# A change to a kernel

A Trainium2 kernel in raw Bass. Each change is traced through the code before it is run; then its result is given, and at the end why.

## The inputs

From the reference program:

~~~python
D_MODEL = 1024
BATCH = 1
SEQ = 256
DEPTH = 2
GRID_W = 64
CTX_LEN = 256
HEAD_DIM = 64
N_SLOTS = D_MODEL // HEAD_DIM
CONV_CH = D_MODEL // 2
CONV_W = 3
NA_HEADS = N_SLOTS // 2
NA_ROWS = 8
NA_COLS = 16
SWA_HEADS = N_SLOTS // 2
SWA_KV_HEADS = max(1, SWA_HEADS // 4)
SWA_WINDOW = 128
BLOCK = 128
DIFF_HEADS = N_SLOTS // 4
D_FF = 256 * math.ceil(8 * D_MODEL / 3 / 256)
N_EXPERTS = 8
TOP_K = 2
D_FF_EXPERT = D_FF // 2
ROPE_THETA = 10000.0
EPS = 1e-6
NEG = -1e30
N_EVEN = (DEPTH + 1) // 2
N_ODD = DEPTH // 2
NA_W = NA_HEADS * HEAD_DIM
EV_Q = 3 * CONV_CH + NA_W
EV_KV = 2 * NA_W
EV_OUT = CONV_CH + NA_W
C_Q = SWA_HEADS * HEAD_DIM
C_KV = SWA_KV_HEADS * HEAD_DIM
D_QK = DIFF_HEADS * 2 * HEAD_DIM
D_V = DIFF_HEADS * 2 * HEAD_DIM
OD_Q = C_Q + D_QK
OD_KV = 2 * C_KV + D_QK + D_V
OD_OUT = C_Q + D_V
NORM_EPS = 1e-6
D_FF_2 = 2816
CONV_CH_2 = 1024
CONV_WIDTH = 31
SSM_D_INNER = 1024
SSM_HEAD_DIM = 64
SSM_HEADS = SSM_D_INNER // SSM_HEAD_DIM
SSM_GROUPS = 2
def setup_inputs(seed=0):
    out = dict(first_inputs(seed))
    for name, value in second_inputs(seed + 1).items():
        if name != "x":
            out[name + "_2"] = value
    return out
def setup_inputs(seed=0):
    import zlib
    import numpy as np
    out = dict(_drawn_inputs(seed))
    spreads = {}
    factors = {'ev_q_g': 8.0,
     'ev_k_g': 8.0,
     'ev_rpb': 8.0,
     'od_cq_g': 8.0,
     'od_ck_g': 8.0,
     'od_sink': 8.0,
     'od_dq_g': 6.592,
     'od_dk_g': 3.808,
     'od_lam_q1': 2.892,
     'od_lam_k2': 4.086,
     'od_subln_g': 3.364,
     'conv_dw_b_2': 2.708,
     'conv_ln_b_2': 5.211,
     'ssm_conv_b_2': 3.173}
    for name, (base, spread) in spreads.items():
        noise = np.random.default_rng([zlib.crc32(name.encode()), seed]).standard_normal(out[name].shape)
        drawn = base * np.exp(spread * noise) if base else spread * noise
        out[name] = jnp.asarray(drawn.astype(out[name].dtype))
    for name, factor in factors.items():
        out[name] = (out[name] * factor).astype(out[name].dtype)
    return out
~~~

## The kernel

This version passes the check below. Parts that the changes do not touch are left out, as marked.

~~~python
from contextlib import ExitStack
import concourse.bass as bass
from concourse import mybir
import numpy as np
F32 = mybir.dt.float32
F32R = mybir.dt.float32r
ACT = mybir.ActivationFunctionType
ALU = mybir.AluOpType
AX = mybir.AxisListType
P = 128
TOK = 256
NT = TOK // P
D = 1024
# ... lines 14 to 35 left out
def twice(count, ahead):
    if count.turn is None:
        return 2 * count.n + ahead
    return count.turn * (2 * count.per) + (2 * count.n + ahead)
# ... lines 40 to 51 left out
        self.eng, self.sem, self.plan, self.key, self.n = eng, sem, plan, key, 0
    def put(self, ins, name=None):
        ins.then_inc(self.sem, 1)
        self.n += 1
        for each in name if isinstance(name, tuple) else (name,):
            if each:
                self.plan["new"][each] = (self.key, self.n)
        return ins
# ... lines 60 to 62 left out
def constants():
# ... lines 64 to 66 left out
    after = (i[:, None] > i[None, :]) * 1.0
# ... lines 68 to 73 left out
    before = np.broadcast_to((e[None, :] < e[:, None]).reshape(1, -1) * 1.0, (P, EXPERTS * EXPERTS))
    iota = np.broadcast_to(np.arange(TOK + 1) * 1.0, (P, TOK + 1))
    base = np.concatenate([ident, upto, after, lat, ctx, before, pick, iota], 1)
# ... lines 77 to 81 left out
    band = np.where(np.abs(key - tok[..., None]) <= 128, 0.0, -1e30)
# ... lines 83 to 97 left out
def program(nc, a, out, plan):
# ... lines 99 to 102 left out
    def sem(name):
        if name not in sems:
            sems[name] = ctx.enter_context(nc.semaphore(name))
        return sems[name]
# ... lines 107 to 122 left out
    ident, upto, after = kb[:, 0:P], kb[:, P:2 * P], kb[:, 2 * P:3 * P]
    pick_lat, pick_ctx = kb[:, 3 * P:4 * P], kb[:, 4 * P:5 * P]
    before = kb[:, 5 * P:5 * P + 64]
# ... lines 126 to 165 left out
    R_O = region("o", pl=([P, NT, OW], F32), pc=([P, NT, OW - OQ], F32), sq=([P, NT, QK], F32),
                 gain=([P, 4, HD], F32), qT=([P, 8, TOK], F32), kT=([P, 6, 2 * TOK], F32),
                 band=([P, NT, TOK], F32R), rope=([P, 2, NT, HD], F32), one=([P, P], F32R),
# ... lines 169 to 175 left out
    R_M = region("m", hhi=([P, FT, TOK], F32R), hlo=([P, FT, TOK], F32R), xmhi=([P, NT, D], F32R),
# ... lines 177 to 185 left out
    psum = [ctx.enter_context(nc.psum_tensor(f"bank{i}", [P, N], F32)) for i in range(8)]
    G, U, O, T = psum[0:2], psum[2:4], psum[4:6], psum[6:8]
# ... lines 188 to 212 left out
    class Load:
        def __init__(self, eng):
            self.eng, self.r = eng, Count()
        def unit(self, src, kt, n):
            slot = self.r.n % RAWS
            if self.r.n >= RAWS:
                self.eng.wait_ge(sem("w_lo"), twice(self.r, 2 - 2 * RAWS))
            to = raw[slot][:, 0:3:2, 0:n] if kt == 2 else raw[slot][:, 0:kt, 0:n]
            self.eng.dma_start(to, src).then_inc(sem(f"raw_in{slot}"), 16)
            self.r.n += 1
        def after(self, name):
            if not plan["dry"]:
                key, n = old[name]
                self.eng.wait_ge(sem(f"{key}_done"), n)
# ... lines 227 to 229 left out
    class Split:
        def __init__(self, eng, high):
            self.eng, self.high = eng, high
            self.r = Count()
            self.used = Count()
            self.total = old.get("units", (0, 10 ** 6))[1]
            self.beside, self.steps, self.tiles_out = None, 0, 0
            self.shapes, self.until = {}, None
        def with_(self, beside):
            self.beside, self.steps = beside, 0
        def half(self, j):
# ... lines 241 to 247 left out
            if self.high:
# ... lines 249 to 253 left out
                if 2 * self.r.n + j >= 4:
                    self.eng.wait_ge(sem("w_used"), twice(self.r, j - 3))
                nc.scalar.activation(whole, part, ACT.Copy).then_inc(sem("w_hi"), 1)
            else:
                self.eng.wait_ge(sem("w_hi"), twice(self.r, j + 1))
                nc.vector.tensor_tensor(wlo[s][:, 0:rows, 0:n], part, whole.bitcast(F32), ALU.subtract)\
                    .then_inc(sem("w_lo"), 1)
        def step(self, between=None):
            ahead = self.until is None or self.r.n < self.until
            if ahead:
                self.half(0)
            self.used.n += 1
            if between:
                self.eng.wait_ge(sem("w_used"), twice(self.used, 0))
                between()
            if ahead:
                self.half(1)
                self.r.n += 1
            if self.beside:
                self.beside(self.steps)
                self.steps += 1
        def last(self, work):
            self.used.n += 1
            work(lambda: self.eng.wait_ge(sem("w_used"), twice(self.used, 0)))
        def late(self, j):
            self.half(j)
            if j == 1:
                self.r.n += 1
        def first(self):
            self.until = None
            for _ in range(2):
                self.half(0)
                self.half(1)
                self.r.n += 1
# ... lines 288 to 295 stand in the diff
                need = self.needs.pop((t, k0), None)
                if need:
                    need()
                tok = slice(t * P, t * P + P)
                for j, (b0, b1) in enumerate(((0, cut), (cut, kt))):
                    s = (2 * self.r.n + j) % 4
                    if t == 0:
                        self.eng.wait_ge(sem("w_lo"), twice(self.r, j + 1))
# ... lines 304 to 309 left out
                    if t == len(banks) - 1:
                        ins.then_inc(sem("w_used"), 1)
# ... lines 312 to 314 left out
        def unit(self, xh, xl, k0, kt, n, banks, start, stop):
            if (0, k0) in self.needs:
                return self.tile_by_tile(xh, xl, k0, kt, n, banks, start, stop)
            cut = 1 if kt == 2 else 2
            for j, (b0, b1) in enumerate(((0, cut), (cut, kt))):
                s = (2 * self.r.n + j) % 4
                self.eng.wait_ge(sem("w_lo"), twice(self.r, j + 1))
                need = self.needs.pop(k0 + b0, None)
# ... lines 323 to 328 stand in the diff
                        wk = k - b0
                        first = start and k == 0
                        last = stop and k == kt - 1
                        nc.tensor.matmul(bank[:, 0:n], xk_h, whi[s][:, wk, 0:n], start=first, stop=False)
# ... lines 333 to 337 left out
                ins.then_inc(sem("w_used"), 1)
            self.r.n += 1
        def tiles_apart(self, xh, xl, n, pairs, ready):
            for t in range(NT):
                ready(t)
                tok = slice(t * P, t * P + P)
                for u, banks in enumerate(pairs):
                    for j in range(2):
                        s = (2 * (self.r.n + u) + j) % 4
                        if t == 0:
                            self.eng.wait_ge(sem("w_lo"), twice(self.r, 2 * u + j + 1))
# ... lines 349 to 353 left out
                        if t == NT - 1:
                            ins.then_inc(sem("w_used"), 1)
# ... lines 356 to 459 left out
    class FfnAct(Ffn):
        def turned_hi(self, n, tile):
            def work():
# ... lines 463 to 473 left out
        def pair(self, n, former, tile, roots=None):
            def silu():
# ... lines 476 to 478 left out
                for t in range(NT):
                    ins = nc.scalar.activation(sg[:, t, 0:n], G[t][:, 0:n], ACT.Silu,
                                               scale=row_root(t) if self.raw else 1.0)
# ... lines 482 to 487 left out
        def down(self, f, post=None):
# ... lines 489 to 498 left out
    class FfnDve(Ffn):
        def turned_lo(self, n, tile):
            def work():
# ... lines 502 to 528 left out
        def down(self, f, post=None):
            ws = widths(f)
            last = len(spans(f // P)) - 1
            for c, banks in enumerate((O, U)):
                def half_of_y():
                    if post:
                        post(c, banks).then_inc(sem("y_done"), 1)
# ... lines 536 to 539 left out
                for n, _ in enumerate(spans(f // P)):
                    if post and c and n == last:
# ... lines 542 to 544 left out
                        def work(done):
# ... lines 546 to 549 left out
                        self.s.last(work)
# ... lines 551 to 555 left out
    def dense(side, post=None, roots=None):
# ... lines 557 to 561 left out
        else:
            side.pair(N, None, 0, roots=roots)
# ... lines 564 to 570 left out
        else:
            side.down(FF, post)
# ... lines 573 to 579 left out
        def after(self, *names):
            for name in names:
                if plan["dry"]:
                    continue
                key, n = old[name]
                self.eng.wait_ge(sem(f"{key}_done"), n)
    def blocks(cols_, order):
        return [b if isinstance(b, tuple) else (b, min(N, cols_ - b)) for b in (order or range(0, cols_, N))]
    def narrow_units(s, k, cols_, order):
        units = [n for _, n in blocks(cols_, order) for _ in range(k // P // 4)]
        s.shapes.update({s.used.n + i: (2, 2, n) for i, n in enumerate(units) if n < N})
    def project_load(ld, w, k, cols_, first=0, extra=None, order=None):
        for i, (c0, n) in enumerate(blocks(cols_, order)):
            ld.columns(w, k, first + c0, n)
            if extra:
                extra(i)
    def project_pe(e, s, xs, cols_, tag, extra=None, order=None, by_tile=False):
        for i, (c, n) in enumerate(blocks(cols_, order)):
            if e.outs.n >= 3:
                e.eng.wait_ge(sem("out_done"), e.outs.n - 2)
            total = sum(k for _, _, k in xs)
            done = 0
            for xh, xl, k in xs:
                for k0 in range(0, k, 4):
                    banks = (G, U, O)[e.outs.n % 3]
                    if by_tile and c + N >= cols_ and done + 4 == total:
                        s.tile_by_tile(xh, xl, k0, 4, n, banks, done == 0, True, "tile_out")
                    else:
                        s.unit(xh, xl, k0, 4, n, banks, done == 0, done + 4 == total)
                    done += 4
# ... lines 610 to 616 stand in the diff
            def take():
                if post:
                    post(c // N, banks)
                    e.eng.sem_inc(sem("out_done"), 1)
                    return
                if roots and i == 0:
                    roots()
                for t in range(NT):
                    ins = nc.scalar.activation(to(t, c, n), banks[t][:, 0:n], ACT.Copy,
                                               scale=scale(t) if scale else 1.0)
                ins.then_inc(sem("out_done"), 1)
            for u in range(k // P // 4):
                if post and c + N >= cols_ and u == k // P // 4 - 1:
# ... lines 630 to 636 stand in the diff
    def project_dve(e, s, k, cols_, extra=None, post=None, order=None):
        narrow_units(s, k, cols_, order)
        for i, (c, n) in enumerate(blocks(cols_, order)):
            banks = (G, U, O)[e.outs.n % 3]
            for u in range(k // P // 4):
                if post and c + N >= cols_ and u == k // P // 4 - 1:
                    s.last(lambda done: post(1, banks, done))
                    continue
                s.step((lambda: post(c // N, banks)) if post and u == k // P // 4 - 1 else None)
            e.outs.n += 1
            if extra:
                extra(i)
    def tiled(dep, t):
        return dep + str(t) if dep.endswith(":h") else dep
    def rms_act(e, src, tag, *deps):
        for t in range(NT):
            e.after(*(tiled(dep, t) for dep in deps))
# ... lines 654 to 669 left out
    def norm_banks(e, projection):
        if projection == "first":
            return [psum[1], psum[5], psum[6], psum[7]]
        if projection == "beside":
            return G + T
        if not projection:
            return U + O
        pairs = [G, U, O]
        pairs.pop(e.outs.n % 3)
        return pairs[0] + pairs[1]
    def norm_act(e, src, tag, scale, shift, *deps, between=None):
        banks = norm_banks(e, norm_kind(tag))
        if tag == "in_e0":
            e.after(*deps)
        else:
            rms_act(e, src, tag, *deps)
        if between:
            between()
        for k in range(KD):
# ... lines 689 to 692 left out
            e.put(nc.scalar.activation(xf[:, k, :], bank, ACT.Identity, bias=bias, scale=scale(k)),
# ... lines 694 to 701 left out
    def norm_dve(e, src, tag, to=None, between=None):
# ... lines 703 to 746 left out
        s.needs[(0, 0)] = lambda: e.after(f"{tag}:x00")
        s.needs[(1, 0)] = second_tile
        s.needs[(0, 4)] = lambda: e.after(f"{tag}:x01")
        s.needs[(1, 4)] = lambda: e.after(f"{tag}:x11")
# ... lines 751 to 823 left out
        for n, (row, to) in enumerate(vec_sums(p)):
# ... lines 825 to 889 left out
    def resid_half_dve(e, hh, tag, outs, c):
        e.after(tag + ":gate")
        e.eng.wait_ge(sem("out_done"), outs + c + 1)
# ... lines 893 to 900 left out
    def resid_scale_dve(e, tag, outs, c):
        e.after(tag + ":gate")
        e.eng.wait_ge(sem("out_done"), outs + c + 1)
# ... lines 904 to 912 left out
    def resid_dve(e, hh, tag, outs=None, banks=GATES):
        e.after(tag + ":gate")
        if outs is not None:
            e.eng.wait_ge(sem("out_done"), outs)
# ... lines 917 to 926 left out
    def side_load(e, dst, src, name):
        e.eng.dma_start(dst, src).then_inc(sem("in_" + name), 16)
# ... lines 929 to 970 left out
    def late(l, st, chunk_, turn_=None):
        chunks, turn_at = LATE[l, st]
        def extra(i):
            for c in chunks.get(i, ()):
                chunk_(c)
            if turn_ and i == turn_at:
                turn_()
        return extra
# ... lines 979 to 987 left out
    def mod_chunk_pe(e, s):
        if e.outs.n >= 3:
            e.eng.wait_ge(sem("out_done"), e.outs.n - 2)
# ... lines 991 to 1002 left out
    def mod_pe(e, s):
        e.after("spad")
        for n, c in enumerate(EARLY):
# ... lines 1006 to 1008 left out
            if n == 1:
                e.eng.wait_ge(sem("out_done"), 2)
# ... lines 1011 to 1015 left out
    def last_early_pe(e):
        e.eng.wait_ge(sem("out_done"), 4)
        e.put(column_products(EARLY_COLS[1], mr, EARLY[2:4]), "mod0:cols1")
        e.after("in_e0:x1")
    def late_pe(e, s, l, st):
        def turn_():
            e.eng.wait_ge(sem("out_done"), e.outs.n - 1)
# ... lines 1023 to 1025 left out
    def mod_chunk_act(e, s, c):
        bank = (G, U, O)[e.outs.n % 3][0]
        part, c0 = c // 2, c * N % D
        to = {0: mr[0:4, c0:c0 + N], 1: mr[0:4, D + c0:D + c0 + N], 2: gates[0:4, 0, c0:c0 + N],
              3: late_rows[0:4, c0:c0 + N], 4: late_rows[0:4, D + c0:D + c0 + N],
              5: gates[0:4, 1, c0:c0 + N]}[part]
        def take():
            nc.scalar.activation(to, bank[0:4, :], ACT.Copy).then_inc(sem("out_done"), 1)
# ... lines 1034 to 1044 left out
    def first_norm_act(e, half):
        banks = norm_banks(e, "first")
        scale, shift = modulated(0, 0, 0)
# ... lines 1048 to 1056 left out
    def mod_columns_dve(e, i, gain, cols_, name, bank=None):
# ... lines 1058 to 1060 left out
        for st in range(2):
# ... lines 1062 to 1081 left out
        for st in range(2):
# ... lines 1083 to 1090 left out
    class Early:
# ... lines 1092 to 1111 left out
        def cut_dve(self, e, s, r):
            e.after(f"{self.tag}:xe{r}")
            e.eng.wait_ge(sem("w_used"), twice(s.used, 0))
# ... lines 1115 to 1127 left out
    def scores_of(it, i):
        bank, n, adds = SC[i % 2], it["n"], it["adds"]
        ins = nc.tensor.matmul(bank[:, 0:n], it["q"], it["k"], start=True, stop=not adds)
        for j, (l_, r_) in enumerate(adds):
            ins = nc.tensor.matmul(bank[:, 0:r_.shape[-1]], l_, r_, start=False, stop=j == len(adds) - 1)
        return ins
# ... lines 1134 to 1142 left out
    def attn_pe(e, base, items, ready, *deps, turn=None, aside=None, tb=None):
        e.after(*deps)
        last = len(items)
        tb = base if tb is None else tb
        def scores(i):
            if ready:
                ready(e, i)
            if i >= 2:
                e.eng.wait_ge(sem("exp_done"), base + i - 1)
            scores_of(items[i], i).then_inc(sem("scores"), 1)
# ... lines 1153 to 1157 left out
        scores(0)
        for i in range(last):
            if i + 1 < last:
                scores(i + 1)
            e.eng.wait_ge(sem("exp_done"), base + i + 1)
# ... lines 1163 to 1172 left out
    def attn_dve(e, base, items, every=None, tb=None):
        tb = base if tb is None else tb
        def take(i):
# ... lines 1176 to 1180 left out
        for i, it in enumerate(items):
            e.eng.wait_ge(sem("scores"), base + i + 1)
            nc.vector.tensor_reduce(negm[:, i:i + 1], SC[i % 2][:, 0:it["n"]], AX.X, ALU.max, negate=True)\
                .then_inc(sem("max_done"), 1)
            if i >= 1:
                take(i - 1)
            if every:
                every(i)
        take(len(items) - 1)
    def attn_act(e, base, items, also=None, tb=None):
        tb = base if tb is None else tb
        for i, it in enumerate(items):
            if also:
                also(i)
            e.eng.wait_ge(sem("max_done"), base + i + 1)
            if i >= 2:
# ... lines 1197 to 1210 stand in the diff
            if items[i].get("o_free"):
                e.after(items[i]["o_free"])
            product_of(items[i], place[i]).then_inc(sem("out_ready"), 1)
        def turn_over(i):
            u = place[i]
            if items[i].get("pair"):
                e.after(f"merged{i}")
            else:
                e.eng.wait_ge(sem("exp_done"), base + i + 1)
# ... lines 1220 to 1233 stand in the diff
                turn_over(i)
                if waiting is not None:
                    outputs(waiting)
                waiting = i
            odd_aside_pe(e, i)
        def last_turn():
# ... lines 1240 to 1246 stand in the diff
            e.eng.wait_ge(sem("scores"), base + i + 1)
            col = negm[:, it["col"]:it["col"] + 1]
            if "floor" in it:
                e.link(nc.vector.tensor_reduce(col, SC[i % 2][:, :], AX.X, ALU.max, negate=True))
# ... lines 1251 to 1259 stand in the diff
            e.eng.wait_ge(sem("prob_turned"), base + u + 1)
            if u >= 2:
# ... lines 1262 to 1268 stand in the diff
            held = i - 4
            if held >= 0:
                if held in place:
                    e.eng.wait_ge(sem("prob_turned"), base + place[held] + 1)
                else:
                    e.after(f"merged{held + 1}")
            c = it["col"]
            nc.scalar.activation(rows4[i % 4], SC[i % 2][:, :], ACT.Exp, bias=negm[:, c:c + 1], accum_out=den[:, c:c + 1])\
                .then_inc(sem("exp_done"), 1)
            if i - 2 in place and "pair" in it:
                take(i - 2)
        take(len(items) - 1)
# ... lines 1281 to 1292 left out
        items = []
# ... lines 1294 to 1308 left out
    EV_ORDER = [c * N for c in (3, 4, 0, 1, 2, 5)]
# ... lines 1310 to 1316 left out
    def even_pool(e):
# ... lines 1318 to 1322 left out
        for hd in range(NA_H):
            if hd >= 2:
                e.eng.wait_ge(sem("scores"), 2 * (hd - 1))
# ... lines 1326 to 1363 left out
    def even_ctx_dve(e, i, outs):
        if i < NT:
            if i == 0:
                e.eng.wait_ge(sem("out_done"), outs)
# ... lines 1368 to 1383 left out
    def even_lat_act(e, i, outs):
# ... lines 1385 to 1390 left out
        if i in (6, 7):
            if i == 6:
                e.eng.wait_ge(sem("out_done"), outs + 3)
            even_squares_act(e, 0, i - 6)
    def even_ctx_act(e, i, outs):
        if i == 4:
            even_q_out(e, 0, T)
        if i == 6:
            e.eng.wait_ge(sem("out_done"), outs + 3)
# ... lines 1400 to 1416 left out
    def even_ctx_pe(e, i):
# ... lines 1418 to 1430 left out
        if i == 4:
            e.after("convT0", "qk_e:1")
            e.put(turn_pairs(T, rows_(1), 2048), "kT_ps1")
            e.eng.wait_ge(sem("out_done"), e.outs.n - 1)
# ... lines 1435 to 1462 left out
    def conv_tile_dve(e, st, b, to=None, gate=None):
        to = xf if to is None else to
# ... lines 1465 to 1482 left out
    def heads_out_dve(e, tag, n_items, base, head_at):
        e.eng.wait_ge(sem("out_ready"), base + n_items)
        e.eng.wait_ge(sem("exp_done"), base + n_items)
# ... lines 1486 to 1505 left out
    pl, pc, sq, gain, qTo, kTo, band, rope, unit_, gcos, gsin, gcol = (
# ... lines 1507 to 1512 left out
    OD_ORDER = ([c * N for c in (0, 1, 4, 2, 3)], [(0, N), (N, N // 2), (N + N // 2, N)])
# ... lines 1514 to 1520 left out
        s.needs[2] = between
# ... lines 1522 to 1529 left out
        s.needs[6] = second_half
# ... lines 1531 to 1536 left out
    def odd_out_act(e, s):
        def take():
            for t in range(NT):
                ins = nc.scalar.activation(y[:, t, 0:N], OUT_BANKS[0][t][:, :], ACT.Copy)
            ins.then_inc(sem("out_done"), 2)
# ... lines 1542 to 1546 left out
    def odd_resid_dve(e, s):
        e.outs.n += 2
        def work(done):
            e.after("res_o:gate")
            e.eng.wait_ge(sem("out_done"), e.outs.n)
# ... lines 1552 to 1567 left out
        items = []
# ... lines 1569 to 1580 left out
        items = []
# ... lines 1582 to 1601 left out
    def diff_merge_dve(e, base, items, i):
        e.eng.wait_ge(sem("exp_done"), base + i + 1)
# ... lines 1604 to 1609 left out
        e.put(nc.vector.scalar_tensor_tensor(out=other, in0=other, scalar=c, in1=own,
                                             op0=ALU.mult, op1=ALU.add), f"merged{i}")
# ... lines 1612 to 1689 left out
    def odd_q_act(e, i, outs):
# ... lines 1691 to 1695 left out
        if i == 4:
            e.eng.wait_ge(sem("out_done"), outs + 2)
            for t in range(NT):
                e.put(nc.scalar.activation(sq[:, t, 0:OQ], pl[:, t, 0:OQ], ACT.Square), f"sq_q{t}")
    def odd_q_dve(e, s, i, outs):
# ... lines 1701 to 1705 left out
        if i == 4:
            e.after("odd tables")
            e.eng.wait_ge(sem("out_done"), outs + 2)
# ... lines 1709 to 1717 left out
    def odd_k_act(e, i, outs):
        if i == 0:
            plan["new"]["lat keys out"] = ("out", outs)
            e.eng.wait_ge(sem("out_done"), outs)
# ... lines 1722 to 1731 left out
        if i == 3:
            e.eng.wait_ge(sem("out_done"), outs + 2)
# ... lines 1734 to 1750 left out
    def odd_k_dve(e, i, outs):
# ... lines 1752 to 1760 left out
        if i == 3:
# ... lines 1762 to 1772 left out
            for t in range(NT):
                odd_twins_dve(e, pc, t, 0, SS_C + 12 * t, twin_ctx, "twin_ctx")
            for t in range(NT):
                odd_scaled_dve(e, pc, t, 4, 8, SS_C + 12 * t + 4, "k_ctx")
# ... lines 1777 to 1791 left out
    def key_banks(last):
        pairs = [G, U, O]
        pairs.pop(last % 3)
        return pairs
    def odd_twins_pe(e):
        twins, _ = key_banks(e.outs.n)
        e.eng.wait_ge(sem("out_done"), e.outs.n)
        e.after("k_lat", "twin_ctx")
        for b in range(2):
            for i, of in enumerate((twin_lat, twin_ctx)):
                for t in range(NT):
                    c = i * TOK + t * P
                    ins = nc.tensor.transpose(twins[b][:, c:c + P], of[:, t, b * P:b * P + P], ident)
        e.put(ins, "ckT_ps")
    def odd_k_pe(e):
        e.after("k_ctx", "qoT1")
        for b in range(4):
            for t in range(NT):
# ... lines 1810 to 1822 stand in the diff
            e.put(nc.scalar.activation(kTo[:, 2 + 2 * b:4 + 2 * b, 0:TOK], halves(T[b][:, :]), ACT.Copy), "dlT")
    def odd_k_take(e):
        e.after("dkT_ps")
        for b in range(2):
# ... lines 1827 to 1843 left out
    def window_out_dve(e, base, items, half):
        own = den[:, eight(half)]
        e.after(f"sink exps{half}")
        e.eng.wait_ge(sem("exp_done"), base + W_LAST[half] + 1)
# ... lines 1848 to 1854 left out
    def odd_aside_pe(e, i):
        if i == 3:
            odd_lat_pe(e)
        if i in W_TURNS:
            b = W_TURNS.index(i)
            e.after(f"att_w:o{b}")
            for k in range(2):
                for t in range(NT):
# ... lines 1863 to 1869 stand in the diff
            window_sinks_act(e, i // 22)
        if i - 3 in W_TURNS:
            b = W_TURNS.index(i - 3)
# ... lines 1873 to 1879 stand in the diff
            lambda_total_dve(e)
        if i in (9, 20):
            window_sinks_dve(e, base, i // 20)
        if i in (11, 24):
            window_out_dve(e, base, items, i // 24)
        if i in (17, 29):
            cut_x(e, "cat_o", (i // 29,), lambda b: f"att_w:oT{b}")
        if i == 27:
            diff_shares_dve(e, base, items, 0)
        if i in (27, 28):
            diff_scale_dve(e, 0, i - 27)
        if i in (30, 31):
            diff_squares_dve(e, 0, i - 30)
# ... lines 1893 to 1917 left out
    def diff_out_dve(e, s, base):
        diff_finish_dve(e, 0)
        diff_shares_dve(e, base, O_ITEMS, 1)
# ... lines 1921 to 1936 left out
    def diff_turn_act(e, half):
        e.after(f"att_d:oT_ps{half}", "sublng")
        e.put(nc.scalar.activation(xf[:, 4 + 2 * half:6 + 2 * half, :].rearrange("p k t -> p (k t)"), psum[4 + half][:, :],
                                   ACT.Identity, scale=sublng[:, 0:1]), f"att_d:oT{2 + half}")
    mhi, mlo, xmhi, xmlo, ohi, olo, sel, selT, mask, kept, turn, order, slot_of, weight, share, ids = R_M.values()
# ... lines 1942 to 1953 left out
        s.until = s.used.n + ahead
# ... lines 1955 to 1958 left out
    def moe_norm_act(e):
        rms_act(e, h, "moe", "res_o:h")
        for t in range(NT):
            e.after(f"moe:xT{t}0")
            for k in range(4):
                to, bank = moe_x(t, k)
                scale, shift = moe_scale(k)
                e.put(nc.scalar.activation(to, bank, ACT.Identity, bias=shift, scale=scale), f"moe:xf{t}{k}")
    def moe_norm_dve(e):
        for t in range(NT):
# ... lines 1969 to 1971 left out
            for k in range(4, KD):
                to, bank = moe_x(t, k)
                scale, shift = moe_scale(k)
# ... lines 1975 to 2082 left out
    def select_pe(e, i):
        banks = G
        e.after(f"sel{i}", "weights0")
        for j in range(wide(i)):
            for t in range(NT):
                mine = sel[:, t, j * P:j * P + P].bitcast(F32)
# ... lines 2089 to 2196 left out
    def experts_act(e, f):
        s = f.s
        def turned_hi(i, n, tile):
            def work():
# ... lines 2201 to 2239 left out
    def experts_dve(e, f):
        s = f.s
        def turned_lo(i, n, tile):
            def work():
# ... lines 2244 to 2301 left out
    def post_act(e, s, tag):
# ... lines 2303 to 2306 left out
        def post(c, banks, done=None):
# ... lines 2308 to 2318 left out
    def post_dve(e, tag, i):
# ... lines 2320 to 2322 left out
        def post(c, banks, done=None):
# ... lines 2324 to 2374 left out
    HY_ORDER = [c * N for c in (2, 3, 0, 1, 6, 7, 8, 4, 5)]
# ... lines 2376 to 2392 left out
    def early_conv_act(e, i, outs):
        if i in (4, 5):
            e.eng.wait_ge(sem("out_done"), outs + 2)
# ... lines 2396 to 2419 left out
    def diagonals_pe(e):
        for k in PE_TILES:
            i = k - PE_TILES[0]
            e.after(f"hpad{k // 2}")
            to = psum[6 + i // 2][:, (i % 2) * TOK:(i % 2) * TOK + TOK]
# ... lines 2425 to 2431 left out
    def xbc_pe(e):
        e.eng.wait_ge(sem("out_done"), e.outs.n)
# ... lines 2434 to 2476 left out
    def early_conv_dve(e, i, outs, taps):
        if i in (6, 8):
# ... lines 2479 to 2481 left out
            e.eng.wait_ge(sem("out_done"), outs + 3 + half)
# ... lines 2483 to 2580 left out
    def early_ssm_act(e):
        e.after("dt abs")
        e.link(nc.scalar.activation(ABS, ABS, ACT.Exp, scale=-1.0))
        e.link(nc.scalar.activation(ABS, ABS, ACT.Ln, bias=onec[:, 0:1]))
        e.link(nc.scalar.activation(srow2[:, 1, :], srow2[:, 1, :], ACT.Exp), "a exp")
        e.eng.wait_ge(sem("out_done"), e.outs.n)
# ... lines 2587 to 2641 left out
    def hyb_out_act(e, s, post):
        s.step()
        first, second = ((G, U, O)[(e.outs.n + c) % 3] for c in range(2))
        def take():
            post(0, first)
            e.eng.sem_inc(sem("out_done"), 1)
# ... lines 2648 to 2651 left out
        e.eng.sem_inc(sem("out_done"), 1)
# ... lines 2653 to 2837 left out
        items = []
# ... lines 2839 to 2862 left out
    def dil_act(e, i):
# ... lines 2864 to 2872 left out
        if i % 2 == 0 and 4 <= i < 4 + 2 * 6:
# ... lines 2874 to 2877 left out
            for b in range(2):
# ... lines 2879 to 2883 left out
                e.put(nc.scalar.activation(odd_rows[r][HD:P, 2 * b * TOK:2 * b * TOK + 2 * TOK], T[b][HD:P, :], ACT.Copy,
                                           scale=HD ** -0.5), f"dilqk{r}")
    def dil_pe(e, i):
        if 1 <= i <= 6:
            r = i - 1
            e.eng.wait_ge(sem("out_done"), e.outs.n - 1)
# ... lines 2890 to 2916 left out
    def merge_low_dve(e, base, t):
        e.eng.wait_ge(sem("exp_done"), base + 24 * (t + 1))
# ... lines 2919 to 2959 left out
    def context_conv_pe(e, s):
# ... lines 2961 to 2967 left out
        s.needs[4], s.needs[6] = hidden_part, gate_part
        def extra(i):
# ... lines 2970 to 2988 left out
    def ff0_pe(e, s):
# ... lines 2990 to 2994 left out
        s.needs[4] = turn_first
        def extra(i):
# ... lines 2997 to 3021 left out
        st = int(x is IN_O0)
# ... lines 3023 to 3036 left out
    O_ITEMS, A_ITEMS = odd_items(), dilated_items()
    ATT0 = [0, 16, 32, 48, 64]
# ... lines 3039 to 3042 left out
    with ctx:
        block = ctx.enter_context(nc.Block())
        @block.sync
        def _(sp):
            ld = Load(sp)
            mod_load(ld, 0, EARLY)
            for st in range(2):
                project_load(ld, a["ev_w_in"][0], D, 6 * N, extra=late(0, st, lambda c: mod_load(ld, 0, (c,))),
                             order=EV_ORDER)
# ... lines 3052 to 3132 left out
        def _(act):
# ... lines 3134 to 3141 left out
            for st in range(2):
                s.with_(lambda i, outs=e.outs.n: (even_lat_act, even_ctx_act)[st](e, i, outs))
                project_act(e, s, D, 6 * N, lambda t, c, n: p_e[:, st, t, c:c + n],
                            late(0, st, lambda c: mod_chunk_act(e, s, c)), order=EV_ORDER)
            s.with_(None)
            for st in range(2):
                def squares(i):
                    if st and i in LATE_HI:
                        s.late(LATE_HI.index(i) % 2)
# ... lines 3151 to 3153 left out
                attn_act(e, ATT0[st], E_ITEMS[st], squares)
                s.until = None
                heads_out_act(e, f"att_e{st}")
                s.with_(lambda i, outs=e.outs.n: (context_conv_act, ff0_act)[st](e, i, outs))
                s.until = None if st else s.r.n + 2
                project_act(e, s, D, D, lambda t, c, n: y[:, t, c:c + n])
# ... lines 3160 to 3163 left out
                    dense_mod_act(e, f, st)
                s.with_(None)
            if on(3):
                act.sem_inc(sem("out_done"), 2)
# ... lines 3168 to 3176 stand in the diff
                    diff_turn_act(e, half)
                odd_out_act(e, s)
            if on(4):
# ... lines 3180 to 3182 left out
            if on(5):
                roots = lambda tag: lambda: e.after(f"{tag}:root0", f"{tag}:root1")
                raw_act(e, s, "a0", "res_m", lambda k: gain_b2(0, 0)[:, k:k + 1], None)
                dense(f, post_act(e, s, "ra0"), roots("a0"))
# ... lines 3187 to 3189 left out
                project_act(e, s, D, HYB - SSM_H, lambda t, c, n: p_h[:, t, c:c + n], scale=row_root,
                            roots=roots("in_h"), order=HY_ORDER)
# ... lines 3192 to 3196 left out
            if on(6):
                for tag, l, g_, of, posted in (("a1", 0, 4, "rh", "proj"), ("b0", 1, 0, "ra1", "ffn")):
                    raw_act(e, s, tag, of, lambda k: gain_b2(l, g_)[:, k:k + 1], posted)
                    dense(f, post_act(e, s, "r" + tag), roots(tag))
                raw_act(e, s, "in_at", "rb0", lambda k: gain_b2(1, 2)[:, k:k + 1], "ffn")
                s.with_(lambda i: dil_act(e, i))
                project_act(e, s, D, QKV, lambda t, c, n: p_a[:, t, c:c + n], scale=row_root, roots=roots("in_at"))
                s.with_(None)
                attn_act(e, ATT0[4], A_ITEMS, lambda i: dil_also_act(e, i), tb=TURNED4)
                merge_act(e, 1)
                dil_turn_act(e, 1, psum[6])
                project_act(e, s, D // 2, D, None, post=post_act(e, s, "rat"))
                raw_act(e, s, "b1", "rat", lambda k: gain_b2(1, 4)[:, k:k + 1], "proj")
                dense(f, post_act(e, s, "rb1"), roots("b1"))
        @block.vector
        def _(dve):
# ... lines 3213 to 3220 left out
            for st in range(2):
# ... lines 3222 to 3225 left out
                project_dve(e, s, D, 6 * N, late(0, st, lambda c: mod_chunk_dve(e, s)), order=EV_ORDER)
                if st == 0:
                    mod_columns_dve(e, 1, gain2(0), "late0:cols", "late0")
            e.eng.wait_ge(sem("out_done"), e.outs.n)
            s.with_(None)
            odd_zeros_dve(e, 1)
            for st, src in enumerate((h, hc)):
                def every(i):
# ... lines 3234 to 3237 left out
                    if st and i in LATE_LO:
                        s.late(LATE_LO.index(i) % 2)
# ... lines 3240 to 3246 left out
                attn_dve(e, ATT0[st], E_ITEMS[st], every=every)
                heads_out_dve(e, f"att_e{st}", 16, ATT0[st], lambda half: slice(half, 7 + half, 2))
                cut_x(e, f"cat_e{st}", range(2, 4), lambda b: f"att_e{st}:oT{b}")
                first_out = e.outs.n
                s.until = None if st else s.r.n + 2
# ... lines 3252 to 3261 left out
                    s.with_(None)
                    resid_dve(e, src, f"res_f{st}")
            if on(3):
# ... lines 3265 to 3273 stand in the diff
                odd_resid_dve(e, s)
            if on(4):
                moe_norm_dve(e)
# ... lines 3277 to 3279 left out
            if on(5):
                roots = lambda tag: lambda: e.after(f"{tag}:root0", f"{tag}:root1")
                raw_dve(e, s, "a0", "res_m", lambda k: gain_b2(0, 0)[:, k:k + 1], None)
                dense(f, post_dve(e, "ra0", 0), roots("a0"))
# ... lines 3284 to 3286 left out
                project_dve(e, s, D, HYB - SSM_H, order=HY_ORDER)
# ... lines 3288 to 3292 left out
            if on(6):
                for i, (tag, l, g_, of, posted) in enumerate((("a1", 0, 4, "rh", "proj"), ("b0", 1, 0, "ra1", "ffn"))):
                    raw_dve(e, s, tag, of, lambda k: gain_b2(l, g_)[:, k:k + 1], posted)
                    dense(f, post_dve(e, "r" + tag, 2 + i), roots(tag))
                raw_dve(e, s, "in_at", "rb0", lambda k: gain_b2(1, 2)[:, k:k + 1], "ffn")
                project_dve(e, s, D, QKV)
                every, raw_take = dil_every(e, ATT0[4])
                attn_dve(e, ATT0[4], A_ITEMS, every=every, tb=TURNED4)
                raw_take(5)
                merge_dve(e, ATT0[4])
                dil_cut_dve(e, 1)
                rat = post_dve(e, "rat", 4)
                project_dve(e, s, D // 2, D, post=lambda c, banks, done=None: rat(c, banks, done) if done
                            else e.link(rat(c, banks)))
                raw_dve(e, s, "b1", "rat", lambda k: gain_b2(1, 4)[:, k:k + 1], "proj")
                dense(f, post_dve(e, "rb1", 5), roots("b1"))
                resid2_dve(e, "rb1", 1, 1)
        @block.tensor
        def _(pe):
# ... lines 3312 to 3317 left out
            for st in range(2):
                follow(e, s, f"in_e{st}")
                if st == 0:
                    s.needs[2] = lambda: last_early_pe(e)
# ... lines 3322 to 3331 left out
            e.eng.wait_ge(sem("out_done"), e.outs.n)
            for st in range(2):
# ... lines 3334 to 3336 left out
                e.eng.wait_ge(sem("out_done"), e.outs.n)
                attn_pe(e, ATT0[st], E_ITEMS[st], ready, f"qT{st}", "kT0", "kT1", "qT1", f"convT{st}", f"convU{st}",
# ... lines 3339 to 3341 left out
                extra = (context_conv_pe, ff0_pe)[st](e, s)
                project_pe(e, s, [(xhi, xlo, KD)], D, f"out_e{st}", extra)
            if on(2):
                e.eng.wait_ge(sem("out_done"), e.outs.n)
# ... lines 3346 to 3349 left out
            if on(3):
                e.outs.n += 2
                e.after("in_o0:xe1")
                for st, n in enumerate((OW, OW - OQ)):
                    follow(e, s, f"in_o{st}")
                    def also(i):
# ... lines 3356 to 3368 stand in the diff
                experts_pe(e, f)
                resid_pe(e, "res_m", None, 1, banks=(psum[0], psum[6]))
            if on(5):
                raw_pe(e, s, "a0", "res_m", None)
# ... lines 3373 to 3380 left out
            if on(6):
# ... lines 3382 to 3386 left out
                e.eng.wait_ge(sem("out_done"), e.outs.n)
                attn_pe(e, ATT0[4], A_ITEMS, lambda e, i: e.after(f"raw{i // 8 - 2}") if i % 8 == 0 and i >= 16
# ... lines 3389 to 3419 left out
~~~

## The check

Each version is built for the chip and then run in the instruction-level simulator with its race detector on. The run must end, and the outputs must be finite and agree with the reference within bounds. A version can fail by a data race, a semaphore race, a deadlock, NaN or inf, wrong values, a read of memory that it has not written, or a refusal by the build. The simulator fills memory that was never written with NaN and refuses most reads of bytes that still belong to an earlier tile.

## Change 1, to the kernel above

~~~diff
--- before.py
+++ after.py
@@ -288,8 +288,10 @@
     class Use:
         def __init__(self, eng):
             self.eng, self.r = eng, Count()
-            self.needs = {}
+            self.needs, self.amid = {}, None
             self.tiles_out = 0
+        def between_tiles(self, work):
+            self.amid = work
         def tile_by_tile(self, xh, xl, k0, kt, n, banks, start, stop, mark=None):
             cut = 1 if kt == 2 else 2
             for t, bank in enumerate(banks):
@@ -323,6 +325,9 @@
                 if need:
                     need()
                 for t, bank in enumerate(banks):
+                    if t and self.amid:
+                        self.amid()
+                        self.amid = None
                     for k in range(b0, b1):
                         tok = slice(t * P, t * P + P)
                         xk_h, xk_l = xh[:, k0 + k, tok], xl[:, k0 + k, tok] if xl is not None else None
@@ -610,7 +615,7 @@
             e.outs.n += 1
             if extra:
                 extra(i)
-    def project_act(e, s, k, cols_, to, extra=None, post=None, order=None, scale=None, roots=None):
+    def project_act(e, s, k, cols_, to, extra=None, post=None, order=None, scale=None, roots=None, held=False):
         narrow_units(s, k, cols_, order)
         for i, (c, n) in enumerate(blocks(cols_, order)):
             banks = (G, U, O)[e.outs.n % 3]
@@ -630,7 +635,8 @@
                     s.last(lambda done: post(1, banks, done))
                     e.eng.sem_inc(sem("out_done"), 1)
                     continue
-                s.step(take if u == k // P // 4 - 1 else None)
+                mine = u == k // P // 4 - 1 and not (held and i == len(blocks(cols_, order)) - 1)
+                s.step(take if mine else None)
             e.outs.n += 1
             if extra:
                 extra(i)
@@ -1197,14 +1203,19 @@
                 e.eng.wait_ge(sem("prob_turned"), tb + i - 1)
             nc.scalar.activation(prob[i % 2][:, 0:it["n"]], SC[i % 2][:, 0:it["n"]], ACT.Exp,
                                  bias=negm[:, i:i + 1], accum_out=den[:, i:i + 1]).then_inc(sem("exp_done"), 1)
-    def odd_attn_pe(e, s, base, items, *deps):
-        e.after(*deps)
+    def odd_first_pe(e, items):
+        odd_twins_pe(e)
+        odd_k_pe(e)
+        e.after("band")
+        for i in range(2):
+            e.after(f"ckT{i}")
+            scores_of(items[i], i).then_inc(sem("scores"), 1)
+    def odd_attn_pe(e, s, base, items):
         last, place = len(items), odd_places(items)
         def scores(i):
             if i == FIRST_PAIR:
                 e.after("dlT", "dkT")
-            if i >= 2:
-                e.eng.wait_ge(sem("exp_done"), base + i - 1)
+            e.eng.wait_ge(sem("exp_done"), base + i - 1)
             scores_of(items[i], i).then_inc(sem("scores"), 1)
         def outputs(i):
             e.eng.wait_ge(sem("probT_done"), base + place[i] + 1)
@@ -1220,14 +1231,12 @@
             if u >= 2:
                 e.eng.wait_ge(sem("probT_done"), base + u - 1)
             turned_over(items[i], u, rows4[i % 4]).then_inc(sem("prob_turned"), 1)
-        scores(0)
-        scores(1)
-        odd_k_pe(e)
-        e.eng.wait_ge(sem("out_done"), e.outs.n)
         waiting = None
         for i in range(last):
             if i + 2 < last:
                 scores(i + 2)
+            if i == 0:
+                e.eng.wait_ge(sem("out_done"), e.outs.n)
             if i == last - 1:
                 break
             if i in place:
@@ -1240,7 +1249,7 @@
             turn_over(last - 1)
             outputs(waiting)
         odd_out_pe(e, s, last_turn, lambda: outputs(last - 1))
-    def odd_attn_dve(e, base, items):
+    def odd_attn_dve(e, s, base, items):
         for i, it in enumerate(items):
             if i >= 1 and items[i - 1].get("pair"):
                 diff_merge_dve(e, base, items, i - 1)
@@ -1251,9 +1260,9 @@
                 nc.vector.tensor_tensor(col, col, it["floor"], ALU.min).then_inc(sem("max_done"), 1)
             else:
                 nc.vector.tensor_reduce(col, SC[i % 2][:, :], AX.X, ALU.max, negate=True).then_inc(sem("max_done"), 1)
-            odd_every_dve(e, base, items, i)
+            odd_every_dve(e, s, base, items, i)
         diff_merge_dve(e, base, items, len(items) - 1)
-    def odd_attn_act(e, base, items):
+    def odd_attn_act(e, s, base, items):
         place = odd_places(items)
         def take(i):
             u = place[i]
@@ -1262,7 +1271,7 @@
                 e.eng.wait_ge(sem("out_ready"), base + u - 1)
             nc.scalar.activation(probT[u % 2], PT[u % 2][:, :], ACT.Copy).then_inc(sem("probT_done"), 1)
         for i, it in enumerate(items):
-            odd_also_act(e, i)
+            odd_also_act(e, s, i)
             if i - 2 in place and "pair" not in it:
                 take(i - 2)
             e.eng.wait_ge(sem("max_done"), base + i + 1)
@@ -1810,13 +1819,17 @@
                 at, c = 256 + b * P, b % 2 * TOK + t * P
                 ins = nc.tensor.transpose(T[b // 2][:, c:c + P], pc[:, t, at:at + P], ident)
         e.put(ins, "dkT_ps")
+    def odd_values_act(e, outs, t):
+        c, n = OD_ORDER[1][-1]
+        return nc.scalar.activation(pc[:, t, c:c + n], (G, U, O)[outs % 3][t][:, 0:n], ACT.Copy)
     def odd_twins_act(e):
         twins, _ = key_banks(e.outs.n)
         e.after("ckT_ps")
         for b in range(2):
             e.put(nc.scalar.activation(kTo[:, b, 0:TOK], twins[b][:, 0:TOK], ACT.Copy))
             e.put(nc.scalar.activation(kTo[:, b, TOK:2 * TOK], twins[b][:, TOK:2 * TOK], ACT.Copy, scale=gcol[:, 0:1]),
-                  "ckT")
+                  f"ckT{b}")
+        e.put(odd_values_act(e, e.outs.n, 0))
     def odd_k_out(e):
         e.after("dlT_ps")
         for b in range(2):
@@ -1863,7 +1876,13 @@
                     at, c = (2 * b + k) * P, k * TOK + t * P
                     ins = nc.tensor.transpose(psum[5 + b][:, c:c + P], hc[:, t, at:at + P], ident)
             e.put(ins, f"att_w:oT_ps{b}")
-    def odd_also_act(e, i):
+    ODD_HI, ODD_LO = (3, 4, 7, 8), (4, 5, 8, 9)
+    def odd_also_act(e, s, i):
+        if i == 2:
+            e.eng.wait_ge(sem("w_used"), twice(s.used, 0))
+            odd_values_act(e, e.outs.n - 1, 1).then_inc(sem("out_done"), 1)
+        if i in ODD_HI:
+            s.late(ODD_HI.index(i) % 2)
         if i == 6:
             odd_k_out(e)
         if i in (10, 22):
@@ -1873,7 +1892,9 @@
             e.after(f"att_w:oT_ps{b}")
             e.put(nc.scalar.activation(xf[:, 2 * b:2 * b + 2, :].rearrange("p k t -> p (k t)"), psum[5 + b][:, :], ACT.Copy),
                   f"att_w:oT{b}")
-    def odd_every_dve(e, base, items, i):
+    def odd_every_dve(e, s, base, items, i):
+        if i in ODD_LO:
+            s.late(ODD_LO.index(i) % 2)
         if i == 1:
             odd_k_take(e)
         if i == 8:
@@ -3168,9 +3189,10 @@
                 e.outs.n += 2
                 for st, (dst, n) in enumerate(((pl, OW), (pc, OW - OQ))):
                     s.with_(lambda i, outs=e.outs.n: (odd_q_act, odd_k_act)[st](e, i, outs))
-                    project_act(e, s, D, n, lambda t, c, w: dst[:, t, c:c + w], order=OD_ORDER[st])
+                    s.until = s.used.n + 2 * len(OD_ORDER[1]) if st else None
+                    project_act(e, s, D, n, lambda t, c, w: dst[:, t, c:c + w], order=OD_ORDER[st], held=st == 1)
                 s.with_(None)
-                odd_attn_act(e, ATT0[2], O_ITEMS)
+                odd_attn_act(e, s, ATT0[2], O_ITEMS)
                 expert_shapes(s, 4)
                 for half in range(2):
                     s.step()
@@ -3265,9 +3287,10 @@
                 e.outs.n += 2
                 for st, n in enumerate((OW, OW - OQ)):
                     s.with_(lambda i, outs=e.outs.n: odd_k_dve(e, i, outs) if st else odd_q_dve(e, s, i, outs))
+                    s.until = s.used.n + 2 * len(OD_ORDER[1]) if st else None
                     project_dve(e, s, D, n, order=OD_ORDER[st])
                 s.with_(None)
-                odd_attn_dve(e, ATT0[2], O_ITEMS)
+                odd_attn_dve(e, s, ATT0[2], O_ITEMS)
                 expert_shapes(s, 4)
                 diff_out_dve(e, s, ATT0[2])
                 s.step()
@@ -3356,13 +3379,13 @@
                         if st:
                             odd_q_pe(e, i)
                             if i == 1:
-                                s.needs[6] = lambda: odd_twins_pe(e)
+                                s.needs[6] = lambda: s.between_tiles(lambda: odd_first_pe(e, O_ITEMS))
                         elif i == 0:
                             pe.wait_ge(sem("y_done"), f.ys.n)
                         elif i in (2, 3):
                             IN_O1.turn_pe(e, i - 2)
                     project_pe(e, s, [(xhi, xlo, KD)], n, f"in_o{st}", also, OD_ORDER[st])
-                odd_attn_pe(e, s, ATT0[2], O_ITEMS, "ckT", "band")
+                odd_attn_pe(e, s, ATT0[2], O_ITEMS)
                 odd_resid_pe(e, s)
             if on(4):
                 router_pe(e)
~~~

### Trace

1. The diff in order.
- `Use`: new `amid` slot and `between_tiles`. `unit` runs `amid` once, between tile 0 and tile 1.
- `project_act`: `held` drops the last block's `take` (bank pair to `pc`, one `out_done`).
- PE: new `odd_first_pe` (twins, context keys, scores 0 and 1). `odd_attn_pe` loses the context keys and scores 0 and 1, and its `out_done` wait moves after `scores(2)`.
- `odd_attn_dve` and `odd_attn_act` take `s`.
- ACT: new `odd_values_act` copies the held block. `ckT` becomes `ckT0` and `ckT1`, and tile 0 is copied at the end of `odd_twins_act`.
- `odd_also_act`: tile 1 at item 2, `s.late` at 3, 4, 7, 8. `odd_every_dve`: `s.late` at 4, 5, 8, 9.
- Call sites: `s.until`, `held=st == 1`, the new `needs[6]`.

2. Where `amid` fires. `OD_ORDER[1]` is (0,512), (512,256), (768,512), two units per block. `also(1)` installs `needs[6]`, so block 2 pops it at k0 = 4, j = 1, b0 = 2. The pop stores the work in `amid`. Tile 0 issues its last matmuls with stop, `amid` runs at t = 1, then tile 1 finishes and its last matmul increments `w_used`. `ins` in `unit` is a local that the callback does not touch, so the increment stays on tile 1. Other matmuls between go to other banks if step 4 holds, so tile 1's open group keeps its written bits.

3. Weight counts. Let U be `used.n` when st = 1 starts, with `r.n` = U+2 as `first` leaves it. `until` = U+6. Steps 0 to 3 cut units U+2 to U+5; steps 4 and 5 cut nothing. The last PE half waits `w_lo` >= 2(U+5)+2 = 2U+12, and DVE step 3 brings it to 2(U+6) = 2U+12. ACT's `half` for unit U+5, j = 1, waits `w_used` >= 2U+8, the end of block 1. Neither needs tile 1 of block 2.

4. Do the early scores hit the held pair? `odd_twins_pe` picks its pair by `key_banks(e.outs.n)`, which pops the current pair. In the old code `scores(0)` and `scores(1)` came before `wait_ge(sem("out_done"), e.outs.n)`, while ACT could still be reading the last block's pair. That accepted order means `SC` lies outside this pair; the same holds for `T`, written by `odd_k_pe` before that wait. The definition of `SC` is left out. If `SC` is the twins' pair, score i writes bank i after `ckT{i}`, whose increment follows both reads of `twins[i]`. Tile 1 writes its own bank, and ACT reads only tile 0's. The Trainium skill's PSUM page says collisions are per bank and quadrant, so different banks are safe.

5. Could PE wait for ever inside `amid`? It waits `out_done` >= outs.n, blocks 0 and 1, given by ACT steps 1 and 3. `k_lat` and `twin_ctx` are waited there as before. `k_ctx` is put under DVE's `if i == 3`, after step 3's halves, which need `w_hi` from ACT step 3, which needs `w_used` 2U+8. `qoT1` is now awaited before tile 1. The body of `odd_q_pe` is left out; its calls `also(0)` and `also(1)` come before block 2, while `also(2)` comes after. `qTo` has 8 slots and `T` holds four 256-token blocks, which fits two rounds at i = 0 and 1. ACT's step 4 waits for no `w_used`, so it can reach the twins' take. No printed cycle.

6. Scores' operands. `odd_first_pe` waits `band`, then `ckT0` before item 0, `ckT1` before item 1. Each `ckT{b}` follows latent and context halves of `kTo[:, b]`. Item 0 needs slot 0, item 1 slot 0 or 1; item construction is left out, but four query heads share one KV head, so slot 0 for the first items fits. Queries are covered by `qoT1`, stronger than before. No printed reader of the old `ckT` name remains.

7. Tile 0 copy. `odd_twins_act` uses `e.outs.n` of the block in progress, as PE does. It has waited `ckT_ps`, on a transpose issued after tile 0's stop matmul. The Trainium skill's TensorE page says matmuls complete in program order, so bank 0 is final. Columns 768 to 1280 of `pc` are written; width is 1280. `odd_k_pe` reads columns 256 to 768 only, so it does not need them.

8. Tile 1 copy. At item 2 ACT waits `w_used` >= 2*used.n = 2(U+6) = 2U+12, the end of tile 1. `e.outs.n` has advanced, hence `e.outs.n - 1` picks the same pair. `out_done` receives its third increment after both tiles; ScalarE is strict FIFO by the skill, and tile 0 was issued earlier.

9. First attention items. PE: tile 1, `scores(2)` waits `exp_done` >= base+1; ACT item 0 needs `max_done` base+1, from score 0. Then PE waits `out_done`, supplied at item 2 before ACT waits `max_done` base+3. ACT item 1 needs only score 1. `turn_over(0)` and all products follow this wait, so `PT` and the `pc` values cannot be touched early. Item i >= 2 still waits `base+i-1`. At the end i+2 stops at last-1. The chain closes without a cycle.

10. Late cuts. Unit U+6 j = 0 waits `w_used` >= 2U+9; U+7 j = 1 waits 2U+12. ACT runs them at items 3, 4, 7, 8; DVE waits `w_hi` one item later each time, so ACT is never waiting on DVE for these. Both reach r.n = U+8, as before. Does stale `until` = U+6 block the later `s.step()`? `expert_shapes(s, 4)` follows on both engines; a printed line in that area reads `s.until = s.used.n + ahead`, and the argument 4 fits `ahead`. That gives U+10, so two more units are cut ahead as before.

11. New overlap with tile 1: ACT writes `rows4[0]` and `rows4[1]`, DVE writes `negm` and `kTo` slots, while PE may still read `xhi`, `xlo` and `whi`. The placement of `rows4` is left out. Nothing printed places it over those operands, and `late` waits for `w_used`.

12. The riskiest new access is the held pair's readout beside the early scores and transposes; the old order of scores before the `out_done` wait shows the banks differ, and the moved wait guards `PT` and `pc`. Remaining doubt sits in left-out lines: `odd_q_pe`, the place of `rows4`, the body around `until`. The forecast is a pass.

Verdict before the run: it passes the check (chance of passing: 80 in 100).

### Result

The version passed the check. It also gave the right result on a Trainium2 chip.

## Why change 1 passed

A near version failed with a data race:

~~~text
RaceCondition: Single-core race (core 0)
READ(h_p) without proper synchronization with prior op WRITE(h_p) which is Activation instruction #1185, but this READ is only synchronized with Activation instructions through #1179.
Prior Instruction I-4693 : ACT Activation wait:S[w_used]>=664 out=[dt.float32@h_p_set+1536:[[9248, 128], [1, 512]]] in=[dt.float32@bank4_set:[[512, 128], [1, 512]], 0, dt.float32@ss_set+92:[[96, 128], [1, 1]], 0] func=ActivationFunctionType.Copy 
[cut]
~~~

From that version to this one:

~~~diff
--- before.py
+++ after.py
@@ -1881,5 +1881,5 @@
         if i == 2:
             e.eng.wait_ge(sem("w_used"), twice(s.used, 0))
-            odd_values_act(e, e.outs.n - 1, 1).then_inc(sem("out_done"), 2)
+            odd_values_act(e, e.outs.n - 1, 1).then_inc(sem("out_done"), 1)
         if i in ODD_HI:
             s.late(ODD_HI.index(i) % 2)
~~~

The easiest thing to break was the count on `out_done`. With `held=st == 1`, the last context block passes no `take` to `s.step`, so its single increment disappears, while `e.outs.n += 1` still counts the block on every engine. Tile 0's copy in `odd_twins_act` goes through `e.put`, which steps ACT's own semaphore. Only `odd_values_act(e, e.outs.n - 1, 1).then_inc(sem("out_done"), 1)` repays the block. It follows tile 0's copy on strict FIFO ScalarE (the Trainium skill's PSUM page) and waits `w_used` for both finished tiles, so three blocks give three increments.

The near version added 2 there. `out_done` then ran one ahead of `e.outs.n` for good. The two output blocks hide this, because `odd_out_act` adds 2 in one increment: a surplus of one cannot meet a wait for both. The hybrid projection adds one per block, so a wait there can pass one block early. The message fits: a read of `h_p` is covered only through Activation #1179, while #1185 copies `bank4` into `h_p`. It does not name the reader; a consumer that waits on `out_done` is likely.

The deciding rule comes from the code: each counted block owes `out_done` exactly one. The banks and the PE order held in the run; the definition of `SC` is not printed.

The trace in hindsight. The forecast was right. Step 8 decided it: it counts the third `out_done` increment, places it after both tile copies and explains `e.outs.n - 1`. It did not carry the count on to the later projections, where a surplus shows. The bounds 2U+12, 2U+8 and 2U+9 recount correctly from `twice`, and U+10 from `s.until = s.used.n + ahead`. Steps 3, 4, 5, 6, 10 and 11 leaned on left-out lines: the call of `first`, `SC`, `odd_q_pe`, the item list, `expert_shapes` and `rows4`. The pass settles for the simulator that these cause no race or deadlock; the correct chip result agrees for that run.

To carry over. When a counted block's readout is split and moved out of its usual callback, check that the shared semaphore still gains exactly one for that block, after the last piece, and follow a surplus into later phases, since a bulk increment can hide it.
